# A change to a kernel

A Trainium2 kernel in Tile. Each change is traced through the code before it is run; then its result is given, and at the end why.

## The inputs

From the reference program:

~~~python
D_MODEL = 1024
BATCH = 1
SEQ = 256
DEPTH = 2
CTX_LEN = 256
GRID_W = 64
EPS = 1e-6
ROPE_BASE = 10000.0
BLOCK = 128
A_HEADS = 4
A_QK = 32
A_V = 2 * A_QK
A_W = A_HEADS * A_V
B_HEADS = 6
B_KV = 2
B_HD = 64
WINDOW = 128
B_W = B_HEADS * B_HD
C_HEADS = 4
C_DK = 48
C_DV = 96
C_GATE_RANK = 16
C_GATE_NORM = 16.0
C_CHUNK = 64
C_W = C_HEADS * C_DV
MIX_W = A_W + B_W + C_W
A_QK_W = A_HEADS * 2 * A_QK
B_KV_W = B_KV * B_HD
C_QK_W = C_HEADS * C_DK
IN_SIZES = (A_QK_W, A_QK_W, A_W, B_W, B_KV_W, B_KV_W, C_QK_W, C_QK_W, C_W, C_W, 2 * C_GATE_RANK)
IN_W = 2 * A_QK_W + A_W + B_W + 2 * B_KV_W + 2 * C_QK_W + 2 * C_W + 2 * C_GATE_RANK
D_FF = 2816
N_EXPERTS = 8
TOP_K = 2
D_FF_EXPERT = 3584
kernel_name = 'hybrid_diffattn_swa_gla_moe_prefix_trunk'
_drawn_inputs = setup_inputs
def setup_inputs(seed: int = 0) -> dict:
    key = jax.random.key(seed)
    ks = jax.random.split(key, 26)
    f32 = jnp.float32
    n_dense = (DEPTH + 1) // 2
    n_moe = DEPTH // 2
    def nrm(k, shape, fan_in, gain=1.0):
        return jax.random.normal(k, shape, f32) * (gain * fan_in ** -0.5)
    def gain(k, shape):
        return 1.0 + 0.05 * jax.random.normal(k, shape, f32)
    return {
        'x': jax.random.normal(ks[0], (BATCH, SEQ, D_MODEL), f32),
        'c': jax.random.normal(ks[1], (BATCH, D_MODEL), f32),
        'ctx': jax.random.normal(ks[2], (BATCH, CTX_LEN, D_MODEL), f32),
        'c_ctx': jax.random.normal(ks[3], (D_MODEL,), f32),
        'norm1_g': gain(ks[4], (DEPTH, D_MODEL)),
        'norm2_g': gain(ks[5], (DEPTH, D_MODEL)),
        'ada_w': nrm(ks[6], (DEPTH, D_MODEL, 6 * D_MODEL), D_MODEL, 0.5),
        'ada_b': 0.02 * jax.random.normal(ks[7], (DEPTH, 6 * D_MODEL), f32),
        'w_in': nrm(ks[8], (DEPTH, D_MODEL, IN_W), D_MODEL),
        'w_out': nrm(ks[9], (DEPTH, MIX_W, D_MODEL), MIX_W),
        'a_lambda': 0.1 * jax.random.normal(ks[10], (DEPTH, 4, A_QK), f32),
        'a_norm_g': gain(ks[11], (DEPTH, A_V)),
        'b_sink': jax.random.normal(ks[12], (DEPTH, B_HEADS), f32),
        'c_gate_w2': nrm(ks[13], (DEPTH, 2, C_GATE_RANK, C_HEADS * C_DK), C_GATE_RANK),
        'c_gate_b': 1.0 + 0.1 * jax.random.normal(ks[14], (DEPTH, 2, C_HEADS * C_DK), f32),
        'c_norm_g': gain(ks[15], (DEPTH, C_DV)),
        'ffn_w_gate': nrm(ks[16], (n_dense, D_MODEL, D_FF), D_MODEL),
        'ffn_w_up': nrm(ks[17], (n_dense, D_MODEL, D_FF), D_MODEL),
        'ffn_w_down': nrm(ks[18], (n_dense, D_FF, D_MODEL), D_FF),
        'moe_router': nrm(ks[19], (n_moe, D_MODEL, N_EXPERTS), D_MODEL),
        'moe_w_gate': nrm(ks[20], (n_moe, N_EXPERTS, D_MODEL, D_FF_EXPERT), D_MODEL),
        'moe_w_up': nrm(ks[21], (n_moe, N_EXPERTS, D_MODEL, D_FF_EXPERT), D_MODEL),
        'moe_w_down': nrm(ks[22], (n_moe, N_EXPERTS, D_FF_EXPERT, D_MODEL), D_FF_EXPERT),
        'final_g': gain(ks[23], (D_MODEL,)),
    }
def setup_inputs(seed=0):
    import zlib
    import numpy as np
    out = dict(_drawn_inputs(seed))
    spreads = {}
    factors = {'a_lambda': 4.475, 'a_norm_g': 4.74, 'b_sink': 8.0, 'c_gate_b': 5.132, 'c_norm_g': 5.649}
    for name, (base, spread) in spreads.items():
        noise = np.random.default_rng([zlib.crc32(name.encode()), seed]).standard_normal(out[name].shape)
        drawn = base * np.exp(spread * noise) if base else spread * noise
        out[name] = jnp.asarray(drawn.astype(out[name].dtype))
    for name, factor in factors.items():
        out[name] = (out[name] * factor).astype(out[name].dtype)
    return out
~~~

## The kernel

This version passes the check below. Parts that the changes do not touch are left out, as marked.

~~~python
import itertools
import math
from contextlib import ExitStack
import numpy as np
import concourse.bass as bass
import concourse.tile as tile
from concourse import mybir
from concourse._compat import with_exitstack
F32 = mybir.dt.float32
F32R = mybir.dt.float32r
BF = mybir.dt.bfloat16
I32 = mybir.dt.int32
U32 = mybir.dt.uint32
AF = mybir.ActivationFunctionType
OP = mybir.AluOpType
AX = mybir.AxisListType
PSUM = bass.MemoryType.PSUM
D = 1024
KD = 8
TOK = 512
DFF = 2816
NE = 8
FE = 3584
EPS = 1e-6
LAM_INIT = [0.8 - 0.6 * math.exp(-0.3 * l) for l in range(2)]
DK = 48
def _const_arrays():
# ... lines 28 to 35 left out
    row = np.repeat(np.arange(4, dtype=f), 64)
    col = np.tile(np.arange(64, dtype=f), 4)
    for nm, dim in (("A", 32), ("B", 64)):
# ... lines 39 to 76 left out
class Plan:
# ... lines 78 to 81 left out
        self.last = {}
    def add(self, engine, us, f, after=(), rank=0.0, take=(), give=(), order=()):
        after = [a for a in after if a is not None] + [self.last[n] for n in order if n in self.last]
        self.ops.append((engine, us, f, after, rank, take, give))
        for n in order:
            self.last[n] = len(self.ops) - 1
        return len(self.ops) - 1
# ... lines 89 to 93 left out
    def run(self):
        ends, clock, order = {}, {}, []
        free, back = dict(self.rings), {r: [] for r in self.rings}
# ... lines 97 to 102 left out
        while ready:
# ... lines 104 to 117 left out
            t, _, i = best
# ... lines 119 to 135 left out
        for _, _, f in sorted(order, key=lambda v: v[:2]):
# ... lines 137 to 143 left out
def trunk(ctx: ExitStack, tc: tile.TileContext, A, out, dbg=None):
    nc = tc.nc
    dbg = dbg or {}
    consts = ctx.enter_context(tc.tile_pool(name="consts", bufs=1))
    small = ctx.enter_context(tc.tile_pool(name="small", bufs=4))
    ps = ctx.enter_context(tc.tile_pool(name="ps", bufs=1, space=PSUM))
# ... lines 150 to 155 left out
    def P2(nm="big"):
        return ps.tile([128, 2, 512], F32, name=nm, tag="big", bufs=2)
    def P1(shape=(128, 512), nm="sm"):
        return ps.tile(list(shape), F32, name=nm, tag="sm", bufs=4)
    def KT(shape=(128, 512), dt=F32, nm="t"):
        return longs.tile(list(shape), dt, name=nm, tag="long", bufs=24)
    def K2(shape=(128, 512), dt=F32, nm="t"):
        return k2.tile(list(shape), dt, name=nm, tag="work", bufs=10)
# ... lines 164 to 176 left out
    tt = nc.vector.tensor_tensor
    ts = nc.vector.tensor_scalar
    stt = nc.vector.scalar_tensor_tensor
    mm = nc.tensor.matmul
    def copy_act(o, i):
        act(o, i, AF.Copy)
    def dump(nm, ap):
        if nm in dbg:
# ... lines 185 to 199 left out
        return ring.tile([128, 2048], F32, name="raw", tag="raw", bufs=2)[:, :nk * cols].rearrange("p (k f) -> p k f", k=nk)
    def rsqrt_steps(get, scale, nm):
        w = []
        def begin():
            dst, src = get()
            w.extend([dst] + [small.tile(list(dst.shape), F32, name=nm + x, bufs=2) for x in "vt"])
            ts(w[1], src, scale, EPS, op0=OP.mult, op1=OP.add)
        def root():
            dst, v, t = w
            act(t, v, AF.Ln)
            act(dst, t, AF.Exp, scale=-0.5)
        def newton():
            dst, v, t = w
            tt(t, dst, dst, op=OP.mult)
            tt(t, t, v, op=OP.mult)
            ts(t, t, -0.5, 1.5, op0=OP.mult, op1=OP.add)
            tt(dst, dst, t, op=OP.mult)
        return begin, root, newton
    def rsqrt(dst, src, scale, nm, between=None):
        begin, root, newton = rsqrt_steps(lambda: (dst, src), scale, nm)
        begin()
        root()
        if between:
            between()
        newton()
    plan = Plan(big=2, sm=4, hi=2, lo=2, raw=2, sp=2, work=10, long=24, mixC=2, b16=2, units=5, oC=2)
    add = plan.add
# ... lines 227 to 234 left out
    def start():
# ... lines 236 to 249 left out
        def turned(i, h):
# ... lines 251 to 255 left out
        def squared(i):
            if i == 0:
                w["q"] = k16.tile([128, 4, D], F32, name="sq0", tag="b16", bufs=2)
            act(w["q"][:, i], w["x"][:, i], AF.Square, accum_out=rows0[:, i:i + 1])
        def rows(nm, n, o):
# ... lines 261 to 295 left out
    def rsqrt_ops(get, scale, nm, after, rank, give=()):
        begin, root, newton = rsqrt_steps(get, scale, nm)
# ... lines 298 to 300 left out
    def parts(make, n, after, rank, take=(), give=(), order=()):
# ... lines 302 to 311 left out
    class Weights:
        def __init__(self, load, us, nk, n, rank, views, pieces=None, rings=("hi", "lo"), after=(), load_rank=None):
# ... lines 314 to 317 left out
            for k in range(nk):
# ... lines 319 to 324 left out
                first = h if k == 0 else first
# ... lines 326 to 330 left out
    mods = [consts.tile([128, 48, 2], F32, name=f"mods{l}") for l in range(2)]
    def ada(l, b0, nb, rings, rank, after=()):
# ... lines 333 to 351 left out
        def rows():
            w["rows"] = K2(nm="adar")
            copy_act(w["rows"][:, :n], w["pm"][:, :n])
        def turned():
# ... lines 356 to 377 left out
    def split(dst_hi, dst_lo, src, pieces=1):
# ... lines 379 to 384 left out
    def squares(k, t0, t1, after, rank, place=None):
        n = t1 - t0
        if k == 0:
            def first():
                sumsq["t"] = K2(nm="ssq")[:, :n] if place is None else place
                sumsq["from"] = t0
                act(sumsq["t"], xT[:, 0, t0:t1], AF.Square)
# ... lines 392 to 452 left out
    def norm_mod(l, sec_sc, g, sec_sh, after, rank, lead=None):
        a = consts.tile([128, KD, 2], F32, name=f"a{sec_sc}_{l}")
        t, tiles, shared = {}, {}, {}
# ... lines 456 to 465 left out
        last = None
        for half, before in enumerate(after):
# ... lines 468 to 476 left out
            if half == 0:
                first = add("none", 0.0, places, [b], rank, ["b16", "b16"])
            scaled = []
# ... lines 480 to 484 left out
                tiles[half, k] = add("DVE", len(n.halves) * dve_us(256), lambda n=n, k=k: n.low(k, t["hi"], t["lo"]), [x], r, (),
                                     ["work"])
# ... lines 487 to 496 left out
        raw = wraw(4, cols)
# ... lines 498 to 504 left out
        mm(o, lh, rh, start=start, stop=False)
        mm(o, lh, rl, start=False, stop=False)
        mm(o, ll, rh, start=False, stop=stop)
    def gated(l, kk, p, halves):
# ... lines 509 to 544 left out
        sm = small.tile([128, 2], F32, name="lps", bufs=1)
        nc.vector.tensor_reduce(sm, pr, axis=AX.X, op=OP.add)
# ... lines 547 to 559 left out
    def accumulators(kinds):
        a = {}
        def at(j):
            if j not in a:
                if kinds[j] == "sm":
                    a[j] = P1(nm="acc")
                else:
                    b = P2("acc2")
                    a[j], a[j + 1] = b[:, 0, :], b[:, 1, :]
            return a[j]
        take, give, mate, first = [], [], [], False
        for j, x in enumerate(kinds):
            first = x == "big" and not first
# ... lines 573 to 576 left out
    def group(weights, n_out, one, us, rank, take, korder=False, needs=lambda j, kk: ()):
        last, base = {}, 0
        for w in weights:
            todo = [(j, k) for j in range(n_out) for k in range(len(w.ready))]
# ... lines 581 to 595 left out
    def group_halves(weights, starts, one, ranks, take, tiles):
        last = {}
        rows = [(w, k) for w in weights for k in range(len(w.ready))]
        for half in range(2):
            for kk, (w, k) in enumerate(rows):
                todo = [j for j, t0 in enumerate(starts) if t0 < half * 256 + 256]
# ... lines 602 to 614 left out
    def weights_C(l, hk, rank, load_rank=None):
        def pieces(w, k):
# ... lines 617 to 620 left out
    def weights_B(l, hk, rank):
        def pieces(w, k):
# ... lines 623 to 642 left out
    def mixing(l, base, t, tiles, wC, started=None):
        last = l == 1
        qts = range(2, 4) if last else range(4)
        q0 = 256 if last else 0
        src = A["w_in"][l]
# ... lines 648 to 658 left out
        def dmajor(ws, outs, rank, korder=False):
            at, take, give, mate = accumulators(["big"] * len(outs))
# ... lines 661 to 668 left out
        def tmajor(ws, nm, ts_, fin, rank):
            at, take, give, mate = accumulators(["big"] * len(ts_))
# ... lines 671 to 686 left out
        def silu_r(nm, i, p, after, give, rank):
            w = {}
            def begin():
                T[nm, i] = KT((128, 384), nm=nm + str(i))
                w["e"] = K2((128, 384), nm="rsig")
                act(w["e"], p(), AF.Exp, scale=-1.0)
# ... lines 693 to 710 left out
        uses = {i: [] for i in range(4)}
        state = {}
        turn = {}
        def prepC(i, rank, after=()):
# ... lines 715 to 794 left out
        def step(dr, i, rank, first=False, update=True):
# ... lines 796 to 801 left out
            for pr in range(2):
# ... lines 803 to 821 left out
                before = state.get((dr, pr))
                if own:
                    before = add("DVE", 0.37, entry, [before, done["dec", i, pr], done["Sp", i]], rank)
# ... lines 825 to 830 left out
        def outC(i, have, rank):
# ... lines 832 to 861 left out
            def squared():
                w["sq"] = K2((128, 4, 96), nm="sqC")
                act(w["sq"], w["po"].rearrange("p (h f) -> p h f", h=4), AF.Square)
            def summed():
                w["ss"] = small.tile([128, 4], F32, name="ssC", bufs=2)
                nc.vector.tensor_reduce(w["ss"], w["sq"], axis=AX.X, op=OP.add)
# ... lines 868 to 870 left out
            def turned():
# ... lines 872 to 935 left out
        def high_low(o, src_, q0_, n, after, rank, give=()):
# ... lines 937 to 973 left out
        def exps(u, m, scale):
            if m == 0:
                u["sm"] = small.tile([128, 2], F32, name="smx", bufs=6)
# ... lines 977 to 981 left out
            act(u["e"][m][:, :u["nk"]], u["S"][:, m, :u["nk"]], AF.Exp, bias=u["mx"][:, m:m + 1], scale=scale,
                accum_out=u["sm"][:, m:m + 1])
# ... lines 984 to 990 left out
        def back(u, j, o):
# ... lines 992 to 1040 left out
        def unitB(tq, qt, i, rank):
# ... lines 1042 to 1054 left out
            def scaled(j):
                ts(u["e"][j][:, :u["nk"]], u["e"][j][:, :u["nk"]], u["sm"][:, j:j + 1], None, op0=OP.mult)
# ... lines 1057 to 1081 left out
        def finA(tq, rank):
# ... lines 1083 to 1105 left out
            def scale():
# ... lines 1107 to 1142 left out
        R = base
# ... lines 1144 to 1178 left out
        R = base + 600
# ... lines 1180 to 1204 left out
    def out_proj(l, base, mix, done, end, squares_place=None):
        last = l == 1
        q0 = 256 if last else 0
        src = A["w_out"][l]
# ... lines 1209 to 1227 left out
        R = base + 5200
# ... lines 1229 to 1233 left out
        for c in range(2):
            R = base + 5200 + 100 * c
            halves = [slice(q0, TOK)] if last or c == 0 else [slice(0, 256), slice(256, TOK)]
            for h, s in enumerate(halves):
                packed = len(halves) == 2
                at, take, give, mate = accumulators(["sm"] * 2 if packed else ["sm"] * 4 if last and c == 1 else ["big"] * 4)
                ends = {}
                order = [(m, g) for m in range(4) for g in range(2)]
                if packed and h == 1:
                    order = [(m, g) for x in range(2) for g in range(2) for m in (x, x + 2)]
# ... lines 1244 to 1258 left out
                before = None
                for m in range(4):
# ... lines 1261 to 1270 left out
                    before = add("DVE", 0.0016 * (s.stop - s.start), onto, [ends[m], e, before, end[kk], mod[l, 16 + kk]], base + 50,
# ... lines 1272 to 1282 left out
    def ffn(base, t, tiles, first_rank):
# ... lines 1284 to 1292 left out
        for g in range(2):
# ... lines 1294 to 1296 left out
            for ci, (c0, cn) in enumerate(((0, 512), (512, 512), (1024, 384))):
                R = base + 1000 * g + 100 * ci
                n = cn // 128
                gu = []
                for i, w_ in enumerate((wg, wu)):
                    if (g, ci, i) == (0, 0, 0):
# ... lines 1303 to 1310 left out
                        at, take, give, mate = accumulators(["big"] * 4)
# ... lines 1312 to 1316 left out
                    else:
                        ws = weights(w_, [(f0 + c0, cn)], R + 10 * i)
                        at, take, give, mate = accumulators((["sm"] * 4 if (g, ci, i) == (0, 0, 1) else ["big", "big", "sm", "sm"])[:n])
# ... lines 1320 to 1354 left out
            for c in range(2):
                R = base + 1000 * g + 400 + 100 * c
                final = (g, c) == (1, 1)
                ws = [weights_down(c, g, *k, R, final and k[0] == 0) for k in
                      (((3, 4), (7, 4), (0, 3)) if final else ((0, 4), (4, 4), (8, 3)))]
                k0s = (3, 7, 0) if final else (0, 4, 8)
                for h, s in enumerate([slice(0, 256), slice(256, TOK)] if final else [slice(0, TOK)]):
                    at, take, give, mate = accumulators(["sm"] * 2 if final else ["big", "big", "sm", "sm"])
                    prev, ends, pe = {}, {}, None
                    order = [(i, m) for m in range(4) for i in range(3)] if final else [(i, m) for i in range(3) for m in range(4)]
                    if final and h == 1:
                        order = [(i, m) for x in range(2) for i in range(3) for m in (x, x + 2)]
                    for i, m in order:
                        def product(i=i, m=m, w=ws[i], at=at, s=s, final=final, H=H, k0=k0s[i]):
                            p = at(m // 2)[:, m % 2 * 256:m % 2 * 256 + 256] if final else at(m)
                            ms = slice(m * 128, m * 128 + 128)
# ... lines 1371 to 1375 left out
                        after = [*ws[i].ready, *ready[k0s[i]:k0s[i] + kn], ends.get(m)]
                        new = m not in ends
                        tk = (take[m // 2] if m % 2 == 0 else ()) if final else take[m]
                        finish = m == 3 and (h == 1 or not final)
# ... lines 1380 to 1383 left out
                    used += list(ends.values())
                    before = None
                    for m in range(4):
                        kk = c * 4 + m
                        def onto(m=m, kk=kk, at=at, final=final, h=h):
                            for x in ((h,) if final else range(2)):
                                v = slice(x * 256, x * 256 + 256)
                                p = at(m // 2)[:, m % 2 * 256:m % 2 * 256 + 256] if final else at(m)[:, v]
                                stt(xT[:, kk, v], p, mods[0][:, 40 + kk, 1 - x:2 - x], xT[:, kk, v], op0=OP.mult, op1=OP.add)
                        gv = ["sm"] * (m % 2) if final else give[m]
                        e = ends[m // 2 * 2 + 1 if final else mate[m]]
                        before = add("DVE", 0.0016 * (s.stop - s.start), onto, [ends[m], e, before, mod[0, 40 + kk]], R + 3, (), gv)
                        if g == 1:
                            q = squares(kk, s.start, s.stop, [before, silu], R + 4)
# ... lines 1398 to 1400 left out
                if fill:
                    ada(1, *fill.pop(0), ["mixC", "mixC"], R + 12, read[-1:])
# ... lines 1403 to 1406 left out
    before = [have_x[0]]
    wC = []
    for k in range(0, KD, 2):
        before = ada(0, k, 2, ["long"] * 4, k - 10, before)
        before = ada(0, 8 + k, 2, ["long"] * 4, k - 9, before)
        if k % 4 == 0:
            wC.append(weights_C(0, k // 4, 0.005 + k / 100, k - 9))
    t, tiles = norm_mod(0, 1, g1g[0], 0, [have_x], 0)
    mix, done, end = mixing(0, 0, t, tiles, wC)
    sums = out_proj(0, 0, mix, done, end)
    t, tiles = norm_mod(0, 4, g2g[0], 3, sums, 52, 49)
    sums = ffn(6000, t, tiles, 52.005)
    t, tiles = norm_mod(1, 1, g1g[1], 0, sums, 7505, 7502)
    wC = [weights_C(1, hk, 7505.005 + 0.04 * hk, 8100) for hk in range(2)]
    outs = [("qC", 0, 0, 0), ("kC", 0, 256, 0), ("kC", 1, 384, 0), ("qC", 1, 128, 256)]
    at, take, give, mate = accumulators(["big"] * 4)
    def first_products(j, kk, w, k, s):
        o = outs[j][2]
        mm3(at(j)[:, s], w.w[0][:, k, o:o + 128], w.w[1][:, k, o:o + 128], t["hi"][:, kk, s], t["lo"][:, kk, s],
            kk == 0, kk == KD - 1)
    ends = group_halves(wC, [o[3] for o in outs], first_products, (8110, 8111), take, tiles)
    mix, done, end = mixing(1, 10000, t, tiles, None, (outs, at, ends, give, mate))
    sumsq_last = consts.tile([128, 256], F32)
    out_proj(1, 10000, mix, done, end, sumsq_last)
    NCH = FE // 512
    todo = [(e, c) for e in range(NE) for c in range(NCH)]
    wnames = ("moe_w_gate", "moe_w_up", "moe_w_down")
    def new_pair(n):
        return n < len(todo) and todo[n][1] == 0 and todo[n][0] % 2 == 0
    def expert(e):
        return [A[n][0, bass.ds(e, 1)].rearrange("o d f -> (o d) f") for n in wnames]
    def parts_in(w, c, j):
        return [w[j][hk * 512:(hk + 1) * 512, c * 512:c * 512 + 512] for hk in range(2)]
# ... lines 1440 to 1442 left out
    slots = [("gate", 0, h) for h in range(2)]
    for n in range(len(todo)):
        slots += [("up", n, h) for h in range(2)]
        gate = [("gate", n + 1, h) for h in range(2) if n + 1 < len(todo)]
        down_ = [("down", n, h) for h in range(2)]
        if n == len(todo) - 2:
            slots += gate
        elif n == len(todo) - 1:
            slots += [("down", n - 1, h) for h in range(2)] + down_
        else:
            slots += down_ + gate if new_pair(n + 1) else gate + down_
    def source(kind, n, h):
# ... lines 1455 to 1461 stand in the diff
        i = count[0] if i is None else i
        if i < len(slots):
            src = source(*slots[i]).rearrange("(k p) f -> p k f", p=128)
            if isinstance(raw, list):
# ... lines 1466 to 1472 stand in the diff
        return ring.tile([128, 2048], F32, name="mraw", tag="raw", bufs=2).rearrange("p (k f) -> p k f", k=4)
    places = []
    splits = [0]
    parts = {}
    def new_parts():
        n = splits[0] % 3
        splits[0] += 1
        t = [mo.tile([128, 2048], F32R, name="mhi", tag="hi", bufs=1) if n == 2 else
             ring.tile([128, 2048], F32R, name="mhi", tag="hi", bufs=2),
             ring.tile([128, 2048], F32R, name="mlo", tag="lo", bufs=2)]
        return [v.rearrange("p (k f) -> p k f", k=4) for v in t]
    def halves(raw):
# ... lines 1485 to 1487 left out
    def prepare(i, hi=(0, 2), lo=(0, 2), n=2):
        if i >= len(slots):
            return
        if i not in parts:
            parts[i] = new_parts()
        raw, c = home[i], 4 // n
        for j in range(n):
            for k in range(c * j, c * j + c, 1 if isinstance(raw, list) else c):
                v = slice(k, k + (1 if isinstance(raw, list) else c))
                h, l = [t[:, v] for t in parts[i]]
                w = raw[k][:, None] if isinstance(raw, list) else raw[:, v]
                if j in range(*hi):
                    copy_act(h, w)
                if j in range(*lo):
                    tt(l, w, h, op=OP.subtract)
        if lo[1] == n:
# ... lines 1504 to 1511 stand in the diff
    def early(i):
        if i in (5, 6):
            load([KT(nm="early") for _ in range(4)], i)
            return
        if i > 3:
            places.append(ring_raw())
        load(places[i] if i < 4 else places[-1], i)
    R = 15400
    x, early_loads = done["b16"], {}
    for i in (5, 6, 0, 1, 2, 3, 4, 7):
        if i in (0, 2):
# ... lines 1523 to 1526 left out
    for j in range(4):
        x = add("ACT", 0.52, lambda j=j: prepare(0, (j, j + 1), (0, 0), 4), [x, *done["w_out"].ready], R + j, ["hi", "lo"] if j == 0 else ())
        if j < 2:
            add("DVE", 0.6, lambda j=j: prepare(0, (4, 4), (j, j + 1), 4), [x], R + j)
    x = early_loads[1]
    for j in range(2):
        x = add("ACT", 0.52, lambda j=j: prepare(1, (j, j + 1), (0, 0), 4), [x, *done["w_out"].ready], R + 4 + j, ["hi", "lo"] if j == 0 else ())
    fgain = consts.tile([128, KD], F32)
    final = {}
    def final_load():
        final["r"] = K2((KD, 128), nm="prow")
        nc.sync.dma_start(out=final["r"], in_=A["final_g"].rearrange("(k p) -> k p", p=128))
    def final_turned():
        final["p"] = P1(nm="ppt")
# ... lines 1541 to 1547 stand in the diff
    dump("xa1", xT)
    a2, a2_part = amul(1, 4, g2g[1], "a2_1")
    a2_part()
    phase.close()
    mo = ctx.enter_context(tc.tile_pool(name="moe", bufs=1))
    load(mo.tile([128, 4, 512], F32, name="more0"))
    sumsq["t"] = sumsq_last
    h2 = [KT(nm="h2").rearrange("p (k t c) -> p k t c", k=2, t=2) for _ in range(4)]
    thi = mo.tile([128, 2, D], F32R, name="thi")
    tlo = mo.tile([128, 2, D], F32R, name="tlo")
    acc = [[KT(nm="acc") for h in range(2)] for t in range(2)]
    for i in range(2):
        load(mo.tile([128, 4, 512], F32, name=f"more{i + 1}"))
    onesq = mo.tile([128, 128], F32, name="onesq")
    nc.gpsimd.memset(onesq, 1.0)
    def eight(p, src):
        for k in range(KD):
            nc.tensor.transpose(p[:, k // 4, k % 4 * 128:k % 4 * 128 + 128], src(k), ident)
# ... lines 1566 to 1568 left out
    def part_tile(nm, dt=F32):
        if nm in fixed:
            fixed[nm].append(fixed[nm].pop(0))
            return fixed[nm][-1]
        return KT(dt=dt, nm=nm)
    px, ph = [], []
    def tokens(t):
        px.append(P2("xtk"))
        eight(px[t], lambda k: xT[:, k, 256 + t * 128:384 + t * 128])
    def hidden_rows(t):
        ph.append(P2("h2t"))
        eight(ph[t], lambda k: h2[k // 2][:, k % 2, t])
        copy_act(two(thi[:, t, :]), ph[t])
    def hidden_low(t):
        tt(two(tlo[:, t, :]), ph[t], two(thi[:, t, :]), op=OP.subtract)
    def residual(t):
        for h in range(2):
            copy_act(acc[t][h], px[t][:, h, :])
    norm = Norm(a2, 1, 3, (1,), lambda nm: KT(nm=nm))
    norm.stats()
    prepare(1, (2, 4), (0, 0), 4)
    prepare(0, (4, 4), (2, 3), 4)
    for t in range(2):
        tokens(t)
    def gap():
        residual(0)
        prepare(0, (4, 4), (3, 4), 4)
    rsqrt(*norm.for_root(), 1.0 / D, "nr", gap)
    norm.spread()
    prepare(1, (4, 4), (0, 1), 4)
    plT = P1((NE, 256), nm="lgp")
    for k in range(KD):
        norm.gained(k)
        norm.shifted(k, h2[k // 2][:, k % 2])
        mm(plT, rt[:, k, :], h2[k // 2][:, k % 2].rearrange("p t c -> p (t c)"), start=k == 0, stop=k == KD - 1)
    prepare(1, (4, 4), (1, 3), 4)
    lgT = KT(nm="lgT")[:NE, :256]
    nc.vector.tensor_copy(lgT, plT)
    pl = P1((128, 2, NE), nm="lgt")
# ... lines 1608 to 1610 left out
    prepare(2, (0, 2), (0, 0), 4)
# ... lines 1612 to 1616 left out
    lg = mo.tile([128, 2, NE], F32, name="lg")
    nc.vector.tensor_copy(lg, pl)
    rank = mo.tile([128, 2, NE], F32, name="rank")
    cmp_, tie = [KT(nm=nm)[:, :128].rearrange("p (t a b) -> p t a b", t=2, a=NE) for nm in ("cmp", "tie")]
# ... lines 1621 to 1623 left out
    tt(cmp_, oth, own, op=OP.is_gt)
    tt(tie, oth, own, op=OP.is_ge)
    nc.vector.copy_predicated(cmp_, elow, tie)
    nc.vector.tensor_reduce(rank, cmp_, axis=AX.X, op=OP.add)
    selb = mo.tile([128, 2, NE], F32, name="selb")
    ts(selb, rank, 2.0, None, op0=OP.is_lt)
    ppos = P1((128, 2, NE), nm="ppos")
    mm(ppos[:, 0, :], C("before"), selb[:, 0, :], start=True, stop=True)
    mm(ppos[:, 1, :], C("before"), selb[:, 1, :], start=True, stop=False)
    mm(ppos[:, 1, :], onesq, selb[:, 0, :], start=False, stop=True)
    prepare(1, (4, 4), (3, 4), 4)
    pos = mo.tile([128, 2, NE], F32, name="pos")
    stt(pos, ppos, 1.0, selb, op0=OP.add, op1=OP.mult)
    OH = {}
    def one_hot(e0):
        OH[e0 // 2] = mo.tile([128, 2, 2, 128], F32R, name="OH", tag="OH", bufs=2)
        tt(OH[e0 // 2], C("iota")[:, None, None].to_broadcast([128, 2, 2, 128]),
           pos[:, :, e0:e0 + 2, None].to_broadcast([128, 2, 2, 128]), op=OP.is_equal)
    def gathering(oh, n):
        xh, xl = [[part_tile(nm, F32R)[:, :2 * n].rearrange("p (k s) -> p k s", k=2) for _ in range(4)] for nm in ("xh", "xl")]
        def piece(k, dst, src, copy):
            p = P1((128, 2, 256), nm="gth")[:, :, :n]
            for kk in range(2):
                for t in range(2):
                    mm(p[:, kk, :], src[:, t, (k + kk) * 128:(k + kk + 1) * 128], oh[t], start=t == 0, stop=t == 1)
            copy(dst[k // 2], p)
        return (xh, xl), [lambda k=k, v=v: piece(k, *v) for k in range(0, KD, 2)
                          for v in ((xh, thi, copy_act), (xl, tlo, nc.vector.tensor_copy if k % 4 else copy_act))]
# ... lines 1652 to 1654 left out
    prepare(2, (2, 4), (0, 0), 4)
    for t in range(2):
        hidden_low(t)
    sel = mo.tile([128, 2, 2, NE], F32, name="sel")
    tv = mo.tile([128, 2, 2], F32, name="tv")
    tmp = mo.tile([128, 2, 2, NE], F32, name="tmp")
    ex = mo.tile([128, 2, 2], F32, name="ex")
    comb = mo.tile([128, 2, NE], F32, name="comb")
    def chosen():
        for n in range(2):
            ts(sel[:, n], rank, float(n), None, op0=OP.is_equal)
    def their_logits():
        for n in range(2):
            tt(tmp[:, n], sel[:, n], lg, op=OP.mult)
    def as_values():
        for n in range(2):
            nc.vector.tensor_reduce(tv[:, n, :], tmp[:, n], axis=AX.X, op=OP.add)
    def exponential():
        tt(ex[:, 1], tv[:, 1], tv[:, 0], op=OP.subtract)
        act(ex[:, 1], ex[:, 1], AF.Exp)
        nc.scalar.preload_act_table_set("silu_and_others")
    def combined(n):
        for t in range(2):
            if n:
                ts(comb[:, t], sel[:, 1, t], ex[:, 1, t:t + 1], None, op0=OP.mult)
            else:
                stt(comb[:, t], sel[:, 0, t], ex[:, 0, t:t + 1], comb[:, t], op0=OP.mult, op1=OP.add)
    combine = [lambda: ts(ex[:, 0], ex[:, 1], 1.0, None, op0=OP.add), lambda: nc.vector.reciprocal(ex[:, 0], ex[:, 0]),
               lambda: tt(ex[:, 1], ex[:, 1], ex[:, 0], op=OP.mult), lambda: combined(1), lambda: combined(0)]
    X = {}
    X[0], gather = pair(0)
    for f in gather[::2]:
        f()
    for f, g in zip(gather[1::2], (chosen, their_logits, as_values, exponential)):
        f()
        g()
    most = mo.tile([1, 1], mybir.dt.int32, name="most")
    def largest_count():
        pcnt = P1((1, NE), nm="pcnt")
        for t in range(2):
            mm(pcnt, ones, selb[:, t, :], start=t == 0, stop=t == 1)
        cmax = mo.tile([1, 1], F32, name="cmax")
# ... lines 1697 to 1716 stand in the diff
            u["s"] = sg = mo.tile([128, 512], F32, name="msg", tag="msg", bufs=1)
            act(sg, gu[:, 0, :], AF.Silu)
            tt(sg, sg, gu[:, 1, :], op=OP.mult)
        def parts_():
            pt = P1(nm="mtp")
            for k in range(4):
                nc.tensor.transpose(pt[:, k * 128:(k + 1) * 128], u["s"][:, k * 128:(k + 1) * 128], ident)
            hid_t = [part_tile("hid", F32R) for _ in range(2)]
# ... lines 1725 to 1736 stand in the diff
            u["o"] = mo.tile([128, 256], F32R, name="ohT", tag="ohT", bufs=1)
            p = P1((128, 256), nm="ohp")
            for t in range(2):
                nc.tensor.transpose(p[:, t * 128:(t + 1) * 128], oh[t].bitcast(F32), ident)
            copy_act(u["o"], p)
        def gated(h):
            u["y", h] = part_tile("my")
            tt(u["y", h], py[h], rows["g2row"][h], op=OP.mult)
        def parts_(h):
            u["p", h] = [part_tile("gated", F32R) for _ in range(2)]
            split(*u["p", h], u["y", h])
        def back(h, t):
            p = P1(nm="sct")
# ... lines 1750 to 1785 stand in the diff
            gus[n] = P2("gu")
# ... lines 1787 to 1817 stand in the diff
                    f()
# ... lines 1819 to 1839 stand in the diff
                             (8, ("parts_", 1)), (10, ("back", 1, 0)), (11, ("back", 1, 1))):
                    at(i + j, scatter[f])
    by_hand.close()
    largest = nc.values_load(most, min_val=0, max_val=256)
    with tc.If(largest > 128):
        for nm, n, dt in (("xh", 4, F32R), ("xl", 4, F32R), ("hid", 2, F32R), ("gated", 2, F32R), ("oh", 1, F32R),
                          ("my", 1, F32), ("fy", 3, F32)):
            fixed[nm] = [KT(dt=dt, nm=nm) for _ in range(n)]
            for t in fixed[nm]:
                nc.gpsimd.memset(t.bitcast(F32), 0.0)
        fixed["fy"] += fixed["my"]
        with tc.For_i(0, NE, 1) as e:
            col = mo.tile([128, 2, 2], F32, name="col")
            for i, v in enumerate((pos, comb)):
                nc.vector.tensor_copy(col[:, i, :], v[:, :, bass.ds(e, 1)].rearrange("p t o -> p (t o)"))
            oh = part_tile("oh")[:, :256].rearrange("p (t s) -> p t s", t=2)
            for t in range(2):
                ts(col[:, 0, t:t + 1], col[:, 0, t:t + 1], -128.0, None, op0=OP.add)
                ts(oh[:, t, :], C("iota"), col[:, 0, t:t + 1], None, op0=OP.is_equal)
            oh = [oh[:, t, :] for t in range(2)]
            w = expert(e)
            x, pieces = gathering(oh, 128)
            for f in pieces:
                f()
            py = [P1(nm=f"py{h}") for h in range(2)]
            def at_once(src):
                p = places[0]
                places.append(places.pop(0))
                nc.sync.dma_start(out=p, in_=src.rearrange("(k p) f -> p k f", p=128))
                return halves(p)
            for c in range(NCH):
# ... lines 1871 to 1882 stand in the diff
                for v in (("gated", h), ("parts_", h), ("back", h, 0), ("back", h, 1)):
                    f[v]()
        final_norm()
_INS = ["x", "c", "ctx", "c_ctx", "norm1_g", "norm2_g", "ada_w", "ada_b", "w_in", "w_out", "a_lambda", "a_norm_g",
        "b_sink", "c_gate_w2", "c_gate_b", "c_norm_g", "ffn_w_gate", "ffn_w_up", "ffn_w_down", "moe_router",
        "moe_w_gate", "moe_w_up", "moe_w_down", "final_g"]
def kernel(**inputs):
    import concourse.bacc as bacc
    from concourse.bass_utils import run_bass_kernel_spmd
    nc = bacc.Bacc("TRN2", target_bir_lowering=False, num_devices=1)
    arrays = {f"in_{n}": np.ascontiguousarray(inputs[n]) for n in _INS}
    arrays["in_consts"] = CARR
    A = {n[3:]: nc.dram_tensor(n, a.shape, mybir.dt.from_np(a.dtype), kind="ExternalInput").ap()
         for n, a in arrays.items()}
    out = nc.dram_tensor("out", (1, 256, D), F32, kind="ExternalOutput").ap()
# ... lines 1898 to 1901 left out
~~~

## The check

Each version is built for the chip and then run in the instruction-level simulator with its race detector on. The run must end, and the outputs must be finite and agree with the reference within bounds. A version can fail by a data race, a semaphore race, a deadlock, NaN or inf, wrong values, a read of memory that it has not written, or a refusal by the build. The simulator fills memory that was never written with NaN and refuses most reads of bytes that still belong to an earlier tile. Tile gives a tile its slot at its first write; tiles of one tag take their slots in the order in which the code first writes them, while other ready work may be reordered; a deadlock over slots is found when the kernel is built. The race detector takes semaphore waits and drains, with what follows from them, as order. Queue order serves between TensorE's matmuls and transposes, except in the row-tile case below; on another engine it does not order a compute instruction's write after an earlier compute instruction's read, whatever the distance. It also counts as data races, when nothing orders them, two engines on one PSUM bank and 32-partition quadrant, reads included; two matmuls from different row tiles of one tiling mode into one bank and quadrant; and two Pool instructions in which different Q7 cores both read or both write the same 16 partitions, the cores being counted from each operand's start partition. A wait on an engine's compute instruction covers its earlier compute instructions. Most reads of SBUF or PSUM bytes last written under another tensor's name are refused, padding included.

## Change 1, to the kernel above

~~~diff
--- before.py
+++ after.py
@@ -1455,7 +1455,6 @@
         e, c = todo[n]
         return (parts_out(W[e], c) if kind == "down" else parts_in(W[e], c, ("gate", "up").index(kind)))[h]
     ONCE = 5
-    last_of_list = []
     count = [0]
     home = {}
     def load(raw, i=None):
@@ -1466,7 +1465,9 @@
                 for k, v in enumerate(raw):
                     nc.sync.dma_start(out=v, in_=src[:, k])
             else:
-                nc.sync.dma_start(out=raw, in_=src)
+                for k in range(0, 4, 1 if i + 8 >= len(slots) else 4):
+                    v = slice(k, k + (1 if i + 8 >= len(slots) else 4))
+                    nc.sync.dma_start(out=raw[:, v], in_=src[:, v])
             home[i] = raw
         count[0] += 1
     def ring_raw():
@@ -1504,8 +1505,6 @@
             home.pop(i)
             if i != ONCE:
                 load(raw)
-            if isinstance(raw, list) and count[0] > len(slots):
-                last_of_list.append(i)
     def early_places():
         t = k16.tile([128, 2, 4, 512], F32, name="early", tag="b16", bufs=2)
         places.extend([t[:, 0], t[:, 1]])
@@ -1541,7 +1540,7 @@
         nc.tensor.transpose(final["p"][:, :KD], final["r"], ident[:KD, :KD])
     x = add("DMA", 0.45, final_load, [have_x[0]], 10300, ["work"])
     x = add("PE", 0.1, final_turned, [x], 10300, ["sm"], ["work"])
-    add("DVE", 0.1, lambda: nc.vector.tensor_copy(fgain, final["p"][:, :KD]), [x], 10300, (), ["sm"])
+    add("DVE", 0.1, lambda: ts(fgain, final["p"][:, :KD], -0.5, None, op0=OP.mult), [x], 10300, (), ["sm"])
     by_hand = ctx.enter_context(ExitStack())
     by_hand.enter_context(tc.manual_schedule())
     plan.run()
@@ -1697,20 +1696,23 @@
         nc.vector.tensor_reduce(cmax, pcnt, axis=AX.X, op=OP.max)
         nc.vector.tensor_copy(most, cmax)
     rows = {}
-    def row(nm, v, h):
-        if h == 0:
-            rows[nm] = [KT(nm=nm) for _ in range(2)]
-        p = P1(nm="rowp")
+    def row(p, v, h):
         for k in range(4):
             mm(p[:, k * 128:(k + 1) * 128], v[:, h * 4 + k].to_broadcast([128, 128]), ident, start=True, stop=True)
-        copy_act(rows[nm][h], p)
-    def gate_up(w, x, o, hk, out, passes=(0, 3)):
+    def g2_row(h):
+        if h == 0:
+            rows["g2row"] = [KT(nm="g2row") for _ in range(2)]
+        p = P1(nm="rowp")
+        row(p, mods[1][:, 40:48, 0:1], h)
+        copy_act(rows["g2row"][h], p)
+    def order(by_rows):
+        return [[(i, k) for i in range(3)] for k in range(4)] if by_rows else [[(i, k) for k in range(4)] for i in range(3)]
+    def gate_up(w, x, o, hk, out, passes):
         (xh, xl), (wh, wl) = x, w
-        for i in range(*passes):
+        for i, k in passes:
             a, b = ((xh, wh), (xh, wl), (xl, wh))[i]
-            for k in range(4):
-                kk = hk * 4 + k
-                mm(out, a[kk // 2][:, kk % 2, o:o + 128], b[:, k, :], start=i + kk == 0, stop=i == 2 and kk == KD - 1)
+            kk = hk * 4 + k
+            mm(out, a[kk // 2][:, kk % 2, o:o + 128], b[:, k, :], start=i + kk == 0, stop=i == 2 and kk == KD - 1)
     def hidden(gu):
         u = {"t": []}
         def product():
@@ -1725,12 +1727,11 @@
             u["t"] += [v.rearrange("p (k s) -> p k s", k=4) for v in hid_t]
             split(*hid_t, pt)
         return u["t"], product, parts_
-    def down(w, c, out, th, tl, passes=(0, 3)):
+    def down(w, c, out, th, tl, passes):
         wh, wl = w
-        for i in range(*passes):
+        for i, k in passes:
             a, b = ((th, wh), (th, wl), (tl, wh))[i]
-            for k in range(4):
-                mm(out, a[:, k, :], b[:, k, :], start=i + c + k == 0, stop=i == 2 and c == NCH - 1 and k == 3)
+            mm(out, a[:, k, :], b[:, k, :], start=i + c + k == 0, stop=i == 2 and c == NCH - 1 and k == 3)
     def scattering(oh, weight, py):
         u = {}
         def turned():
@@ -1750,36 +1751,73 @@
             for i in range(2):
                 mm(p, u["o"][:, t * 128:(t + 1) * 128], u["p", h][i], start=i == 0, stop=i == 1)
             stt(acc[t][h], p, weight[t], acc[t][h], op0=OP.mult, op1=OP.add)
-        return {"turned": turned, **{(f.__name__, h): lambda f=f, h=h: f(h) for h in range(2) for f in (gated, parts_)},
+        def last():
+            u["y", 1] = part_tile("my")
+            pieces = [slice(256 * c, 256 * c + 256) for c in range(2)]
+            for c in pieces:
+                tt(u["y", 1][:, c], py[1][:, c], rows["g2row"][1][:, c], op=OP.mult)
+            p = [[P1(nm="sct") for t in range(2)] for h in range(2)]
+            for t in range(2):
+                for i in range(2):
+                    mm(p[0][t], u["o"][:, t * 128:(t + 1) * 128], u["p", 0][i], start=i == 0, stop=i == 1)
+                for c in pieces:
+                    mm(p[1][t][:, c], u["o"][:, t * 128:(t + 1) * 128].bitcast(F32), u["y", 1][:, c], start=True, stop=True)
+            return [[lambda h=h, t=t: stt(acc[t][h], p[h][t], weight[t], acc[t][h], op0=OP.mult, op1=OP.add)
+                     for t in range(2)] for h in range(2)]
+        return {"turned": turned, "last": last, **{(f.__name__, h): lambda f=f, h=h: f(h) for h in range(2) for f in (gated, parts_)},
                 **{("back", h, t): lambda h=h, t=t: back(h, t) for h in range(2) for t in range(2)}}
-    def final_norm(*before):
+    def final_norm(last=None):
         ss = mo.tile([128, 2, 2], F32, name="fss", tag="fss")
+        var, rs, tmp = [mo.tile([128, 2], F32, name=nm, tag=nm) for nm in ("fvar", "frs", "ftmp")]
         y = [[part_tile("fy") for h in range(2)] for t in range(2)]
-        v, g = acc, rows["fgrow"]
+        v = acc
+        before = last and last()
+        p = P2("rowf")
+        g = [p[:, h] for h in range(2)]
         for h in range(2):
-            for t in range(2):
-                if before:
-                    before[h][t]()
-                act(y[t][h], v[t][h], AF.Square, accum_out=ss[:, t, h:h + 1])
-        tt(y[1][0], v[1][0], g[0], op=OP.mult)
-        sm, rs = mo.tile([128, 2], F32, name="fsm", tag="fsm"), mo.tile([128, 2], F32, name="frs", tag="frs")
-        tt(sm, ss[:, :, 0], ss[:, :, 1], op=OP.add)
-        rsqrt(rs, sm, 1.0 / D, "frs", lambda: tt(y[0][0], v[0][0], g[0], op=OP.mult))
-        for t in range(2):
-            act(y[t][0], y[t][0], AF.Copy, scale=rs[:, t:t + 1])
-            stt(y[t][1], v[t][1], rs[:, t:t + 1], g[1], op0=OP.mult, op1=OP.mult)
-            for h in range(2):
-                nc.sync.dma_start(out=out[0, t * 128:(t + 1) * 128, h * 512:h * 512 + 512], in_=y[t][h])
+            row(g[h], fgain[:, :, None], h)
+        def squared(h, t):
+            if before:
+                before[h][t]()
+            act(y[t][h], v[t][h], AF.Square, accum_out=ss[:, t, h:h + 1])
+        def begin(t):
+            ts(var[:, t:t + 1], ss[:, t, 0:1], 1.0 / D, EPS, op0=OP.mult, op1=OP.add)
+        def root(t):
+            m, x, r = [w[:, t:t + 1] for w in (var, tmp, rs)]
+            stt(m, ss[:, t, 1:2], 1.0 / D, m, op0=OP.mult, op1=OP.add)
+            act(x, m, AF.Ln)
+            act(r, x, AF.Exp, scale=-0.5)
+        def newton(t):
+            m, x, r = [w[:, t:t + 1] for w in (var, tmp, rs)]
+            stt(x, r, m, r, op0=OP.mult, op1=OP.mult)
+            stt(r, x, -3.0, r, op0=OP.add, op1=OP.mult)
+        def scaled(t, h):
+            stt(y[t][h], v[t][h], rs[:, t:t + 1], g[h], op0=OP.mult, op1=OP.mult)
+            nc.sync.dma_start(out=out[0, t * 128:(t + 1) * 128, h * 512:h * 512 + 512], in_=y[t][h])
+        for h, t in ((0, 0), (1, 0), (0, 1)):
+            squared(h, t)
+        begin(0)
+        root(0)
+        squared(1, 1)
+        begin(1)
+        newton(0)
+        scaled(0, 0)
+        root(1)
+        scaled(0, 1)
+        newton(1)
+        for h in range(2):
+            scaled(1, h)
     later = {16 + i: [f] for i, f in enumerate(combine)}
     later[25] = [largest_count]
     for h in range(2):
-        later[12 + 2 * h] = [lambda h=h: row("g2row", mods[1][:, 40:48, 0:1], h)]
+        later[12 + 2 * h] = [lambda h=h: g2_row(h)]
     per = 6 * NCH
     for e in range(2, NE, 2):
         later.setdefault(per * e - 20, []).append(lambda e=e: one_hot(e))
     def at(i, f):
         later.setdefault(i, []).append(f)
     gus, py, hid, within = {}, {}, {}, {}
+    near = len(slots) - 5
     for i, (kind, n, h) in enumerate(slots):
         e, c = todo[n]
         if kind == "gate" and h == 0:
@@ -1787,31 +1825,29 @@
         if kind == "down" and h == 0 and c == 0:
             py[e] = [P1(nm=f"py{j}") for j in range(2)]
         final = n == len(todo) - 1
-        n_ = 4 if i + 10 > len(slots) else 2
+        n_ = 4 if i + 10 >= len(slots) else 2
         w = parts[i]
-        for passes in ((0, 1), (1, 2), (2, 3)):
+        for j, passes in enumerate(order(i + 10 >= len(slots))):
             if kind == "down":
                 down(w, c, py[e][h], *hid[n], passes)
             else:
                 gate_up(w, X[e // 2], 128 * (e % 2), h, gus[n][:, ("gate", "up").index(kind), :], passes)
-            if passes[0] == 0:
-                if i in within:
-                    within.pop(i)()
-                if i > 0:
+            if (i, j) in within:
+                within.pop((i, j))()
+            if i not in (near, near + 1):
+                if j == 0 and i > 0:
                     prepare(i + 2, (0, n_), (0, 0), n_)
-            if passes[0] == 1:
-                prepare(i + 2, (n_, n_), (0, n_), n_)
-        if last_of_list:
-            last_of_list.pop()
-            for h_ in range(2):
-                at(i + 1 + h_, lambda h_=h_: row("fgrow", fgain[:, :, None], h_))
+                if j == 1:
+                    prepare(i + 2, (n_, n_), (0, n_ - (i == len(slots) - 3)), n_)
         for f in later.pop(i, ()):
             f()
         if kind == "up" and h == 1:
             hid[n], product, turned = hidden(gus.pop(n))
             product()
+            if i == near:
+                prepare(i + 2, (0, n_), (0, n_), n_)
             if not new_pair(n + 1):
-                within[i + 2] = turned
+                within[{len(todo) - 2: (i + 3, 0), len(todo) - 1: (i + 1, 3)}.get(n, (i + 2, 0))] = turned
             else:
                 X[(e + 1) // 2], gather = pair(e + 1)
                 for f in gather[:4] + [turned] + gather[4:6]:
@@ -1819,21 +1855,18 @@
                 later[i + 1] = gather[6:] + later.get(i + 1, [])
         if i == len(slots) - 3:
             nc.scalar.preload_act_table_set("natural_log_exp_and_others")
-        if kind == "down" and h == 0 and c == NCH - 1:
+        if i == near + 1:
+            prepare(i + 2, (0, n_), (0, n_), n_)
+        if kind == "up" and h == 0 and c == NCH - 2:
             scatter = scattering([OH[e // 2][:, t, e % 2, :] for t in range(2)], [comb[:, t, e:e + 1] for t in range(2)], py[e])
             scatter["turned"]()
-            if final:
-                scatter["gated", 0]()
-                scatter["parts_", 0]()
+        if kind == "down" and h == 0 and final:
+            scatter["gated", 0]()
+            prepare(i + 1, (n_, n_), (n_ - 1, n_), n_)
+            scatter["parts_", 0]()
         if kind == "down" and h == 1 and c == NCH - 1:
             if final:
-                def first(t):
-                    if t == 0:
-                        scatter["gated", 1]()
-                    scatter["back", 0, t]()
-                    if t == 0:
-                        scatter["parts_", 1]()
-                final_norm([lambda: first(0), lambda: first(1)], [scatter["back", 1, 0], scatter["back", 1, 1]])
+                final_norm(scatter["last"])
             else:
                 scatter["gated", 0]()
                 for j, f in ((1, ("gated", 1)), (3, ("parts_", 0)), (5, ("back", 0, 0)), (6, ("back", 0, 1)),
@@ -1871,12 +1904,12 @@
                 gu = P2("gu")
                 for j in range(2):
                     for h, src in enumerate(parts_in(w, c, j)):
-                        gate_up(at_once(src), x, 0, h, gu[:, j, :])
+                        gate_up(at_once(src), x, 0, h, gu[:, j, :], sum(order(False), []))
                 t, product, turned = hidden(gu)
                 product()
                 turned()
                 for h, src in enumerate(parts_out(w, c)):
-                    down(at_once(src), c, py[h], *t)
+                    down(at_once(src), c, py[h], *t, sum(order(False), []))
             f = scattering(oh, [col[:, 1, t:t + 1] for t in range(2)], py)
             f["turned"]()
             for h in range(2):
~~~

### Trace

1. The hunks in order.
- `last_of_list` goes, together with its append in `prepare`.
- `load`: slots with `i + 8 >= len(slots)` get four DMAs, one per `k`, into `raw[:, v]`.
- `fgain` becomes −0.5 times the final gain.
- `row` takes its PSUM target. `g2_row` wraps it. `order(by_rows)` lists `(i, k)` pairs, and `gate_up` and `down` walk them.
- `scattering.last`: four "sm" tiles "sct", one "my" tile, fp32 matmuls.
- `final_norm`: gain rows stay in a "big" PSUM tile, new `fvar` and `ftmp`, own Newton step.
- Main loop: `near`, `n_` bound, moved `prepare` calls, `within` keyed by `(i, j)`, `scattering` moved to "up", `h == 0`, `c == NCH - 2`.
- The `If` branch passes `sum(order(False), [])`.

2. Counts. `todo` has 8 × 7 = 56 entries, and `len(slots)` = 6 × 56 = 336. Ordinary n: up 6n+2, 6n+3, then gate n+1 and down n fill 6n+4..6n+7. Tail: up54 at 326, 327; gate55 at 328, 329; up55 at 330, 331; down54 at 332, 333; down55 at 334, 335. `near` = 331. Row order and `n_ = 4` start at i = 326. Split loads cover 328..335.

3. Accumulation flags in row order. Gate: `start=i + kk == 0` holds for (0,0) at hk 0, the first pair issued. `stop` holds for (2,3) at hk 1, the last. Down: `start=i + c + k == 0` fires only at c = 0 (slot 300 onward for expert 7, pass order), and `stop` at (2,3) of c = 6. All twelve pairs appear once in either order.

4. Is every slot's hi and lo part written before use? For i ≤ 330, j = 0 writes hi of i+2 and j = 1 writes lo with `(0, n_)`. With n = 4, c = 1 and `k` runs 0..3. At i = 331 the inner calls are skipped, and `if i == near: prepare(i + 2, (0, n_), (0, n_), n_)` covers slot 333. `if i == near + 1` covers 334. At i = 333, hi of 335 is whole and lo is `(0, 3)`. At i = 334, `prepare(i + 1, (n_, n_), (n_ - 1, n_), n_)` writes row 3 of lo and pops `home`. Slots 336 and 337 return at once. Every part is complete before its slot.

5. Do the part rings deadlock? "lo" has two slots, so lo of i+2 waits on the matmuls of slot i. In row order those reads are traced after the DVE write for j = 2, 3. The matmuls of slot i need nothing from later DVE work: `hid` and `X` were split earlier. `turned` at (330,0) needs `product` of 327. At (332,3) all of slot 332's matmuls are already issued. How `manual_schedule` treats a write traced ahead of the old tile's readers is not printed. The old code already traced lo of i+2 at pass 1 ahead of pass 2's matmuls, which read only `wh`; here `wl` readers of rows 2 and 3 also follow. Those readers sit on TensorE, and the waiting `tt` sits on DVE, so the printed lines form no cycle. At 331 the lo write is moved behind `product()`, so `tt(sg, ...)` does not queue behind it.

6. `within` keys. n = 54: up h1 at 327, key (330, 0), and `hid[54]` is first read at 332. n = 55: 331, key (332, 3), which exists since row order has j = 0..3; `hid[55]` is read at 334. Ordinary n: key (6n+5, 0), down at 6n+6. For n = 53: up h1 at 321, key (323,0), down at 324. "msg" has one slot: `turned` of 54 at 330 reads it before `product` of 55 at 331 rewrites it.

7. The moved `scattering`. For e = 0, n = 5, i = 32. `py[0]` is created at down n = 0, slot 6. `comb` is complete at `later[20]`. `OH[e // 2]` is made at `42e − 20` of the pair's even expert, well before n = 7e+5. "ohT" has one slot. Expert e's last `back` runs at i+11, where down h1 of c = 6 is 42e+43, or 42e+41 before a new pair, so at most 42e+54. The next `turned` is at 6(7e+12)+2 = 42e+74, after the release. The variable `scatter` is rebound there, and `at(i + j, scatter[f])` has already captured the functions. For e = 7 the creation is at 326 and its use at 334, 335. The "ohp" tile takes a third "sm" slot beside `py`'s two, of four.

8. Does `last` fit in four "sm" slots? Live at entry: py0, py1. py0 was last read by `gated(0)` at 334, which is DVE work issued earlier. py1 is read by the two `tt` lines at the head of `last`, which need only slot 335's matmuls. First writes go p[0][0], p[1][0], p[0][1], p[1][1]. Two free slots, then the two released `py` slots, serve them. No release depends on a later instruction, because `mtp` of 55 was split at 332. Four tiles are live, the limit exactly.

9. `mm(p[1][t][:, c], ..., start=True, stop=True)` twice in one bank. The Trainium skill, "PSUM — Partial Sum Buffer", says a first matmul clears bits but not data, and that packing is fine when nothing accumulates. Columns 0..255 keep their values. Operands: `u["o"]` bitcast to F32 with an F32 `u["y", 1]`, both fp32 in SBUF, same tensor name. One-hot values 0 and 1 are exact in either view.

10. `final_norm` gain rows. `P2("rowf")` takes a "big" slot; gu54 and gu55 were consumed by `product` at 327 and 331. Each half is one bank, written by TensorE and read only by DVE in `scaled`, with one PSUM input. The "sct" tiles are also read only by DVE, so no second reading engine meets those banks. Inside the `If`, `last and last()` gives `None`, and the tile is made again. Tags with one slot are released by the first `final_norm`'s readers.

11. Arithmetic. `begin`: var = ss0/D + EPS. `root`: var += ss1/D, r = exp(−0.5 ln var). `newton`: x = r·m·r, r ← (x − 3)·r = −2 × r(1.5 − 0.5x). `scaled` gives v · (−2 r') · (−0.5 g) = v r' g. `fgain` has no other printed reader. Order: `begin(0)` and `root(0)` follow squared (0,0), (1,0); `begin(1)` follows (0,1), `root(1)` follows (1,1). `before[h][t]` updates `acc[t][h]` ahead of its square. `y[t][h]` is written by ACT, then DVE, then read by DMA, all tracked on one tile.

12. "long" slots. The two "fgrow" tiles go and `parts_(1)` is skipped at the end, so the tail holds fewer. The list-homed slot keeps its own branch in `load`.

13. Weighing. No step leads to a fault. The riskiest places are the four "sct" tiles, closed by the leading `tt(u["y", 1][:, c], py[1][:, c], ...)` that releases py1, and the lo ring in row order, whose blocking readers need no later DVE work. A slot deadlock or a build refusal of the bitcast matmul remains possible through unprinted lines. The forecast is a pass.

Verdict before the run: it passes the check (chance of passing: 73 in 100).

### Result

The version passed the check.

## Why change 1 passed

A near version deadlocked:

~~~text
DeadlockException: Deadlock detected!
Tile gu_17093 (needed by I-17024, BassTileLoopBlock from kernel.py::1852) is waiting for a slot of tag 'big' of pool 'ps' (bufs=2); only 1 of that tag's slots is held (by rowf_16912), but this control-flow block can't start until as many are free as its body uses.
If the tiles on a line above must be live at the same time, raise bufs= for their tag or give some of them another tag.
  line 1899, in kernel: with tile.TileContext(nc) as tc:
~~~

From that version to this one (the hunks that bear on the fault; 7 others are left out):

~~~diff
--- before.py
+++ after.py
@@ -1704,15 +1706,12 @@
         row(p, mods[1][:, 40:48, 0:1], h)
         copy_act(rows["g2row"][h], p)
-    def gain_row(h):
-        if h == 0:
-            rows["fgrow"] = P2("rowf")
-        row(rows["fgrow"][:, h], fgain[:, :, None], h)
-    def gate_up(w, x, o, hk, out, passes=(0, 3)):
+    def order(by_rows):
+        return [[(i, k) for i in range(3)] for k in range(4)] if by_rows else [[(i, k) for k in range(4)] for i in range(3)]
+    def gate_up(w, x, o, hk, out, passes):
         (xh, xl), (wh, wl) = x, w
-        for i in range(*passes):
+        for i, k in passes:
             a, b = ((xh, wh), (xh, wl), (xl, wh))[i]
-            for k in range(4):
-                kk = hk * 4 + k
-                mm(out, a[kk // 2][:, kk % 2, o:o + 128], b[:, k, :], start=i + kk == 0, stop=i == 2 and kk == KD - 1)
+            kk = hk * 4 + k
+            mm(out, a[kk // 2][:, kk % 2, o:o + 128], b[:, k, :], start=i + kk == 0, stop=i == 2 and kk == KD - 1)
     def hidden(gu):
         u = {"t": []}
@@ -1754,24 +1752,60 @@
                 mm(p, u["o"][:, t * 128:(t + 1) * 128], u["p", h][i], start=i == 0, stop=i == 1)
             stt(acc[t][h], p, weight[t], acc[t][h], op0=OP.mult, op1=OP.add)
-        return {"turned": turned, **{(f.__name__, h): lambda f=f, h=h: f(h) for h in range(2) for f in (gated, parts_)},
+        def last():
+            u["y", 1] = part_tile("my")
+            pieces = [slice(256 * c, 256 * c + 256) for c in range(2)]
+            for c in pieces:
+                tt(u["y", 1][:, c], py[1][:, c], rows["g2row"][1][:, c], op=OP.mult)
+            p = [[P1(nm="sct") for t in range(2)] for h in range(2)]
+            for t in range(2):
+                for i in range(2):
+                    mm(p[0][t], u["o"][:, t * 128:(t + 1) * 128], u["p", 0][i], start=i == 0, stop=i == 1)
+                for c in pieces:
+                    mm(p[1][t][:, c], u["o"][:, t * 128:(t + 1) * 128].bitcast(F32), u["y", 1][:, c], start=True, stop=True)
+            return [[lambda h=h, t=t: stt(acc[t][h], p[h][t], weight[t], acc[t][h], op0=OP.mult, op1=OP.add)
+                     for t in range(2)] for h in range(2)]
+        return {"turned": turned, "last": last, **{(f.__name__, h): lambda f=f, h=h: f(h) for h in range(2) for f in (gated, parts_)},
                 **{("back", h, t): lambda h=h, t=t: back(h, t) for h in range(2) for t in range(2)}}
-    def final_norm(*before):
+    def final_norm(last=None):
         ss = mo.tile([128, 2, 2], F32, name="fss", tag="fss")
+        var, rs, tmp = [mo.tile([128, 2], F32, name=nm, tag=nm) for nm in ("fvar", "frs", "ftmp")]
         y = [[part_tile("fy") for h in range(2)] for t in range(2)]
-        v, g = acc, [rows["fgrow"][:, h] for h in range(2)]
+        v = acc
+        before = last and last()
+        p = P2("rowf")
+        g = [p[:, h] for h in range(2)]
         for h in range(2):
-            for t in range(2):
-                if before:
-                    before[h][t]()
-                act(y[t][h], v[t][h], AF.Square, accum_out=ss[:, t, h:h + 1])
-        tt(y[1][0], v[1][0], g[0], op=OP.mult)
-        sm, rs = mo.tile([128, 2], F32, name="fsm", tag="fsm"), mo.tile([128, 2], F32, name="frs", tag="frs")
-        tt(sm, ss[:, :, 0], ss[:, :, 1], op=OP.add)
-        rsqrt(rs, sm, 1.0 / D, "frs", lambda: tt(y[0][0], v[0][0], g[0], op=OP.mult))
-        for t in range(2):
-            act(y[t][0], y[t][0], AF.Copy, scale=rs[:, t:t + 1])
-            stt(y[t][1], v[t][1], rs[:, t:t + 1], g[1], op0=OP.mult, op1=OP.mult)
-            for h in range(2):
-                nc.sync.dma_start(out=out[0, t * 128:(t + 1) * 128, h * 512:h * 512 + 512], in_=y[t][h])
+            row(g[h], fgain[:, :, None], h)
+        def squared(h, t):
+            if before:
+                before[h][t]()
+            act(y[t][h], v[t][h], AF.Square, accum_out=ss[:, t, h:h + 1])
+        def begin(t):
+            ts(var[:, t:t + 1], ss[:, t, 0:1], 1.0 / D, EPS, op0=OP.mult, op1=OP.add)
+        def root(t):
+            m, x, r = [w[:, t:t + 1] for w in (var, tmp, rs)]
+            stt(m, ss[:, t, 1:2], 1.0 / D, m, op0=OP.mult, op1=OP.add)
+            act(x, m, AF.Ln)
+            act(r, x, AF.Exp, scale=-0.5)
+        def newton(t):
+            m, x, r = [w[:, t:t + 1] for w in (var, tmp, rs)]
+            stt(x, r, m, r, op0=OP.mult, op1=OP.mult)
+            stt(r, x, -3.0, r, op0=OP.add, op1=OP.mult)
+        def scaled(t, h):
+            stt(y[t][h], v[t][h], rs[:, t:t + 1], g[h], op0=OP.mult, op1=OP.mult)
+            nc.sync.dma_start(out=out[0, t * 128:(t + 1) * 128, h * 512:h * 512 + 512], in_=y[t][h])
+        for h, t in ((0, 0), (1, 0), (0, 1)):
+            squared(h, t)
+        begin(0)
+        root(0)
+        squared(1, 1)
+        begin(1)
+        newton(0)
+        scaled(0, 0)
+        root(1)
+        scaled(0, 1)
+        newton(1)
+        for h in range(2):
+            scaled(1, h)
     later = {16 + i: [f] for i, f in enumerate(combine)}
     later[25] = [largest_count]
@@ -1819,21 +1856,16 @@
         if i == len(slots) - 3:
             nc.scalar.preload_act_table_set("natural_log_exp_and_others")
-        if kind == "down" and h == 0 and c == NCH - 1:
+        if i == near + 1:
+            prepare(i + 2, (0, n_), (0, n_), n_)
+        if kind == "up" and h == 0 and c == NCH - 2:
             scatter = scattering([OH[e // 2][:, t, e % 2, :] for t in range(2)], [comb[:, t, e:e + 1] for t in range(2)], py[e])
             scatter["turned"]()
-            if final:
-                scatter["gated", 0]()
-                scatter["parts_", 0]()
+        if kind == "down" and h == 0 and final:
+            scatter["gated", 0]()
+            prepare(i + 1, (n_, n_), (n_ - 1, n_), n_)
+            scatter["parts_", 0]()
         if kind == "down" and h == 1 and c == NCH - 1:
             if final:
-                def first(t):
-                    if t == 0:
-                        scatter["gated", 1]()
-                    scatter["back", 0, t]()
-                    if t == 0:
-                        scatter["parts_", 1]()
-                for h_ in range(2):
-                    gain_row(h_)
-                final_norm([lambda: first(0), lambda: first(1)], [scatter["back", 1, 0], scatter["back", 1, 1]])
+                final_norm(scatter["last"])
             else:
                 scatter["gated", 0]()
~~~

The tight place is the two-slot PSUM tag "big" at `tc.For_i(0, NE, 1)`. Its body makes `gu = P2("gu")` seven times, once per `c`. The rule comes from the message: a control-flow block cannot start until as many slots of the tag are free as its body uses.

In the near version `gain_row` set `rows["fgrow"] = P2("rowf")` once, before the `If`. Both calls of `final_norm` read that tile, and the second call stands after the loop. So `rowf_16912` held one slot across the loop. Its release needed readers behind the loop, while `gu_17093` waited. One free slot was too few, so the body evidently claims both.

This version makes the tile inside `final_norm`: `p = P2("rowf")`, filled by `row(g[h], fgain[:, :, None], h)`. The first tile's last reader is `scaled(1, 1)`, ahead of the `If`, so both slots are free at the loop. The second call makes its own tile after the loop. The original kernel kept the gain rows in "long" SBUF tiles, which held no "big" slot.

The two transposed-row banks are read only by DVE in `scaled`, and the −2 of `newton` cancels the −0.5 in `fgain`. Whether the run entered the `largest > 128` branch is not shown. A chip run: not run.

The trace in hindsight. One traced line is too broad: step 4 has j = 0 write hi of i+2 for every i ≤ 330, but `if j == 0 and i > 0` skips i = 0. Slot 2's hi part is written before the loop, by `prepare(2, (0, 2), (0, 0), 4)` and `prepare(2, (2, 4), (0, 0), 4)`, so the step's conclusion holds. Step 10 came nearest to the deciding line: it noted that inside the `If` "the tile is made again", but never asked whether a "big" slot was held across `For_i`. Step 13 ranked the "sct" tiles and the lo ring above that risk. The result settles the doubts left open: four "sct" tiles fit the four "sm" slots, the row-order lo ring does not deadlock under `manual_schedule`, and the build accepts the bitcast fp32 matmul. Step 5 rested on unprinted builder behaviour and partly on the old code. Step 7's `OH` timing covers e ≥ 2; the first pair's `one_hot` call is left out.

To carry over. When a change moves a tile into a pool tag with few slots, list every reader, including those after a later `For_i`, and check that the tile is released before any loop whose body allocates from the same tag, unless as many slots as that body uses stay free beside it.
